# A change to a kernel

A Trainium2 kernel in Tile. Each change is traced through the code before it is run; then its result is given, and at the end why.

## The inputs

From the reference program:

~~~python
D_MODEL = 1024
BATCH = 1
SEQ = 1024
DEPTH = 1
FOX_HEADS = 8
FOX_HEAD_DIM = 64
FOX_WIDTH = FOX_HEADS * FOX_HEAD_DIM
Q_BLOCK = 128
FORGET_BIAS_INIT = 5.0
GMLP_GROUPS = 8
GMLP_GROUP_DIM = 64
GMLP_WIDTH = GMLP_GROUPS * GMLP_GROUP_DIM
GMLP_CHUNK = 128
N_EXPERTS = 32
TOP_K = 4
D_FF = D_MODEL
SWIGLU_LIMIT = 7.0
SWIGLU_ALPHA = 1.702
MOE_BLOCK = 128
PLE_DIM = 256
LN_EPS = 1e-5
DEEPNORM_ALPHA = (2.0 * DEPTH) ** 0.25
DEEPNORM_BETA = (8.0 * DEPTH) ** -0.25
OFF_Q = 0
OFF_K = OFF_Q + FOX_WIDTH
OFF_V = OFF_K + FOX_WIDTH
OFF_F = OFF_V + FOX_WIDTH
OFF_U = OFF_F + FOX_HEADS
OFF_GV = OFF_U + GMLP_WIDTH
OFF_GA = OFF_GV + GMLP_WIDTH
OFF_GB = OFF_GA + D_MODEL
D_IN_PROJ = OFF_GB + D_MODEL
SPLIT_POINTS = (OFF_K, OFF_V, OFF_F, OFF_U, OFF_GV, OFF_GA, OFF_GB)
kernel_name = 'hybrid_fox_gmlp_moe_block'
_first_inputs = setup_inputs
_narrow_inputs = setup_inputs
~~~

The reference program's inputs, by name, type and shape:

~~~text
x: float32 [1, 1024, 1024]
p: float32 [1, 1, 1024, 256]
w_in: float32 [1, 1024, 4616]
b_in: float32 [1, 4616]
gmlp_ln_g: float32 [1, 512]
gmlp_ln_b: float32 [1, 512]
w_spatial: float32 [1, 8, 128, 128]
b_spatial: float32 [1, 8, 128]
w_branch_a: float32 [1, 512, 1024]
w_branch_b: float32 [1, 512, 1024]
w_out: float32 [1, 1024, 1024]
b_out: float32 [1, 1024]
ln1_g: float32 [1, 1024]
ln1_b: float32 [1, 1024]
w_router: float32 [1, 1024, 32]
b_router: float32 [1, 32]
w_gate_up: float32 [1, 32, 1024, 2048]
b_gate_up: float32 [1, 32, 2048]
w_down: float32 [1, 32, 1024, 1024]
b_down: float32 [1, 32, 1024]
ln2_g: float32 [1, 1024]
ln2_b: float32 [1, 1024]
w_ple: float32 [1, 256, 1024]
w_ple_gate: float32 [1, 1024, 1024]
b_ple_gate: float32 [1, 1024]
ln3_g: float32 [1, 1024]
ln3_b: float32 [1, 1024]
~~~

## The kernel

This version passes the check below. Parts that the changes do not touch are left out, as marked.

~~~python
import math
from contextlib import ExitStack
import concourse.bass as bass
import concourse.tile as tile
from concourse import mybir
from concourse.bass import ds
from concourse._compat import with_exitstack
FT = mybir.dt.float32
F16 = mybir.dt.float16
BF = mybir.dt.bfloat16
I32 = mybir.dt.int32
U32 = mybir.dt.uint32
AF = mybir.ActivationFunctionType
OP = mybir.AluOpType
AX = mybir.AxisListType
ET = mybir.EngineType
P = 128
T = 1024
D = 1024
NB = T // P
KB = D // P
# ... lines 22 to 24 left out
ALPHA = 2.0 ** 0.25
# ... lines 26 to 29 left out
WIN = [120, 256, 232, 208, 192, 180, 176, 168, 164, 160, 156, 150, 144, 138, 134, 130, 128,
       128, 128, 126, 126, 126, 120, 120, 120, 112, 104, 104, 104, 98, 96, 90]
ORDER = [0, 30, 2, 27, 29, 5, 24, 31, 1, 28, 17, 4, 23, 16, 11, 10, 21, 12, 8, 20, 14, 3, 25, 18, 6, 19, 13, 7, 22, 15, 9, 26]
FULL = [0, 24, 27]
N_T8, N_T4, N_T2 = 15, 16, 4
class Pipe:
    def __init__(self):
        self.n, self.q = 0, {}
    def at(self, delay, f, *args):
        self.q.setdefault(self.n + delay, []).append((f, args))
    def first(self, delay, f, *args):
        self.q.setdefault(self.n + delay, []).insert(0, (f, args))
    def tick(self):
        self.n += 1
        for f, args in self.q.pop(self.n, []):
            f(*args)
    def drain(self):
        while self.q:
            self.tick()
class K:
# ... lines 50 to 54 left out
        self.ps = pool("ps", space=bass.MemoryType.PSUM)
    def t8(self, shape, dtype, name):
        return self.arena.tile(shape, dtype, tag="t8", name=name, bufs=N_T8)
# ... lines 58 to 64 left out
        return self.ps.tile(shape or [P, 512], FT, tag="bank", name="bank", bufs=8)
# ... lines 66 to 71 left out
    def stage(self, parts, cols=256, st=None):
        st = st or (self.t4 if cols <= 128 else self.t8)([P, KB, cols], FT, "stage")
        for sl, src in parts:
            self.nc.sync.dma_start(st[(slice(None), *sl) if isinstance(sl, tuple) else (slice(None), sl)], src)
        return st
    def unit(self, st, cols=256, u=None):
        u = u or (self.t4 if cols <= 128 else self.t8)([P, 2, KB, cols], F16, "unit")
        self.split(u[:, 0], u[:, 1], st, WS)
        return u
    def stage_half(self, src, kh, st=None):
        st = st or self.t8([P, KB // 2, 512], FT, "stage")
        self.nc.sync.dma_start(st, src[512 * kh:512 * kh + 512].rearrange("(k p) c -> p k c", p=P))
        return st
    def rsqrt(self, v, eng=None):
# ... lines 86 to 88 left out
        self.nc.vector.tensor_scalar(y.bitcast(I32), b, -1.0, 1597463007.0, op0=OP.mult, op1=OP.add)
# ... lines 90 to 96 left out
    def moments(self, x, n, eps=EPS, s=None):
# ... lines 98 to 105 left out
        nc.vector.tensor_scalar(v, m[:, 1:2], eps, None, op0=OP.add)
        return m[:, 0:1], self.rsqrt(v)
    def norm(self, x, n, g, b, eps=EPS, s=None, cut=1, then=None):
# ... lines 109 to 112 left out
        for h in range(cut):
            sl = slice(h * n // cut, (h + 1) * n // cut)
            nc.vector.scalar_tensor_tensor(x[:, sl], x[:, sl], mean, g[:, sl], op0=OP.subtract, op1=OP.mult)
            nc.vector.scalar_tensor_tensor(x[:, sl], x[:, sl], r, b[:, sl], op0=OP.mult, op1=OP.add)
# ... lines 117 to 151 left out
        nc.tensor.matmul(ps, lh, rh, start=b == 0, stop=False)
        nc.tensor.matmul(ps, lh, rl, start=False, stop=False)
        nc.tensor.matmul(ps, ll, rh, start=False, stop=b == n - 1)
# ... lines 155 to 169 left out
def pre(k, p):
# ... lines 171 to 173 left out
    xT = [[k.t8([P, 4, T], F16, "xT") for _ in range(2)] for _ in range(2)]
    xt = lambda sl: lambda b: tuple(xT[s][b // 4][:, b % 4, sl] for s in range(2))
    xs = {}
    def load_x(i):
        xs[i] = k.t4([P, D], FT, "xs")
# ... lines 179 to 203 left out
    units = {}
    put_x(0)
    put_x(1)
    units["v0"] = k.unit(st[0], 260)
    put_x(2)
    units["v1"] = k.unit(st[1], 260)
# ... lines 210 to 214 left out
    vh = k.t8([P, NB, 512], F16, "vh")
    vl = k.t8([P, NB, 512], F16, "vl")
    f = k.small([P, NB, H], FT, "f", 1)
    tok = lambda i: slice(i * P, (i + 1) * P)
    def v_tile(i):
        vf = k.t4([P, 520], FT, "vf")
        for s in range(2):
            ps = k.bank()[:, :260]
            three(nc, ps, KB, xt(tok(i)), pair(units[f"v{s}"]))
            sl = slice(s * 260, s * 260 + 260)
            nc.vector.scalar_tensor_tensor(vf[:, sl], bvf[:, sl], WS, ps, op0=OP.mult, op1=OP.add)
# ... lines 226 to 230 left out
    for i in range(NB):
        p.tick()
# ... lines 233 to 256 left out
        if i == 4:
            units["qk", 0] = k.unit(st.pop(0))
        if i == 6:
            units["g0"] = k.unit(st.pop(0))
# ... lines 261 to 266 left out
    def c1():
# ... lines 268 to 271 left out
        nc.vector.tensor_scalar(w8[3], w8[1], 1.0, -1.0, op0=OP.add, op1=OP.add)
# ... lines 273 to 278 left out
    def c2():
        cT = k.t4([H, T], FT, "cT")
        for h in range(2):
# ... lines 282 to 284 left out
            for j in range(4):
                i = 4 * h + j
                o, s = cT[:, i * P:(i + 1) * P], pc[:H, j * P:(j + 1) * P]
                if i:
                    nc.vector.tensor_scalar(o, s, cT[:, i * P - 1:i * P], None, op0=OP.add)
# ... lines 290 to 297 left out
    def qk_group(c, which, half):
        sl = slice(half * 512, half * 512 + 512)
        bias = bqk[:, 4 * which + c:4 * which + c + 1]
        def fin(ps):
            tmp = k.t2([P, 2, 512], F16, "qk_tmp")
            if half == 0 and which == 0:
                stacks[c] = [k.t4([P, 2, T], F16, "stack") for _ in range(3)]
            s = stacks[c]
            nc.scalar.activation(tmp[:, 0], ps, AF.Identity, bias=bias)
            nc.vector.scalar_tensor_tensor(tmp[:, 1], ps, bias, tmp[:, 0], op0=OP.add, op1=OP.subtract)
# ... lines 308 to 316 left out
        return pieces(nc, k.bank, KB, pair(units["qk", c], slice(which * P, which * P + P)), xt(sl),
                      lambda ps: p.at(1, fin, ps))
    qk_groups = lambda c: [g for w in range(2) for hf in range(2) for g in qk_group(c, w, hf)]
    sT = [k.t8([P, 4, T], F16, "sT") for _ in range(2)]
# ... lines 321 to 332 left out
    for n in range(4):
        p.tick()
        for g in qk_group(0, *divmod(n, 2)):
            g()
        if n < 3:
            units[("g1", "u0", "u1")[n]] = k.unit(st.pop(0))
# ... lines 339 to 343 left out
    def g_half(i, which):
# ... lines 345 to 347 left out
        ps = k.bank()
        for s in range(2):
            three(nc, ps[:, 256 * s:256 * s + 256], KB, xt(tok(i)), pair(units[("g0", "g1", "u0", "u1")[2 * which + s]]))
        dst, b = (vg[i], bg) if which == 0 else (ug[i], bu)
        def fin():
            nc.vector.scalar_tensor_tensor(dst, ps, 1.0 / WS, b, op0=OP.mult, op1=OP.add)
# ... lines 354 to 362 left out
    def g_spatial(i, vn):
        ps = k.bank()
# ... lines 365 to 368 left out
        def fin():
            nc.vector.scalar_tensor_tensor(
                s.rearrange("p (g d) -> p g d", g=8), ps.rearrange("p (g d) -> p g d", g=8),
                1.0 / (4.0 * WS), bsp[:, :, None].to_broadcast([P, 8, 64]), op0=OP.mult, op1=OP.add)
# ... lines 373 to 381 left out
    for i in range(NB):
        for which in range(2):
            p.tick()
            g_half(i, which)
        if i == 1:
            units["qk", 1] = k.unit(st.pop(0))
            st.append(qk_stage(2))
    aT = [k.t8([P, 4, T], F16, "aT") for _ in range(2)]
    crow, att = {}, {}
    def a_qk(h, i, q):
        c, hh = divmod(h, 2)
        if c not in crow:
            crow[c] = k.t8([P, 2, T], FT, "crow")
# ... lines 395 to 400 left out
        for b in range(0, n, 512):
# ... lines 402 to 409 left out
            nc.vector.tensor_tensor_reduce(
                out=lg[:, b:b + w], in0=ps[:, :w], in1=crow[c][:, hh, b:b + w], scale=-1.0 / QS,
                scalar=mx[:, 0:1] if b else 3e38, op0=OP.add, op1=OP.min,
# ... lines 413 to 433 left out
        ps = k.bank()[:, :64]
        sl = slice(h * 64, (h + 1) * 64)
# ... lines 436 to 453 left out
    for c in range(4):
        for j in range(NB):
            items += [(2 * c, NB - 1 - j), (2 * c + 1, j)]
        last.add(items[-1])
# ... lines 458 to 460 left out
    for n, it in enumerate(items):
# ... lines 462 to 467 left out
        if r == 2 and c < 2:
            units["qk", c + 2] = k.unit(st.pop(0))
# ... lines 470 to 473 left out
        if r == 2 and c == 2:
            tg = k.t8([P, 2, T], FT, "tga")
            gu = k.unit(st.pop(0))
# ... lines 477 to 480 left out
        q.tick()
        p.tick()
        a_qk(*it, q)
        for _ in range(2 if r < 3 else 1):
            if fill:
                fill.pop(0)()
    mT = [[k.t8([P, 4, T], F16, "mT") for _ in range(2)] for _ in range(2)]
# ... lines 488 to 497 left out
    def merge(j, half, tgs, pss):
        for n in range(2):
            nc.vector.scalar_tensor_tensor(tgs[n], tgs[n], 1.0, pss[n], op0=OP.add, op1=OP.mult)
        nc.vector.scalar_tensor_tensor(tgs[0], tgs[0], 1.0 / 16, tgs[1], op0=OP.mult, op1=OP.add)
        sl = slice(half * 512, half * 512 + 512)
# ... lines 503 to 505 left out
    def w_out(n):
        uo.append(k.unit(wo.pop(n)))
# ... lines 508 to 510 left out
    us = {0: [k.unit(s, P) for s in sts.pop(0)]}
    sts[1] = branch_stage(1)
    tgs = {}
    def gates(j, half):
        if j < 2:
            tgs[j, half] = [tga[j, half], k.t4([P, 512], FT, "tg")]
        else:
            t = k.t4([P, 2, 512], FT, "tg")
            tgs[j, half] = [t[:, 0], t[:, 1]]
            for g in gate_group(us[j][-3], 0, j, 0, half, tgs[j, half][0]):
                g()
            p.tick()
            q.tick()
        for g in gate_group(us[j][-2], 0, j, 1, half, tgs[j, half][1]):
            g()
    def branches(j, half):
        sl = slice(half * 512, half * 512 + 512)
        pss = []
        for src, b0 in ((aT, 0), (sT, 4)):
            pss.append(k.bank())
            three(nc, pss[-1], 4, lambda b: pair(us[j][-1])(b0 + b), lambda b: (src[0][:, b, sl], src[1][:, b, sl]))
        p.at(1, merge, j, half, tgs.pop((j, half)), pss)
    for j in range(KB + 1):
        for half in range(2):
            p.tick()
            q.tick()
            if j < KB:
                gates(j, half)
            if half == 0:
                if j + 1 < KB:
                    us[j + 1] = [k.unit(s, P) for s in sts.pop(j + 1)]
                    if j + 2 < KB:
                        sts[j + 2] = branch_stage(j + 2)
                elif j == KB:
                    w_out(3)
            elif j in (4, 5, 7):
                w_out(len(uo))
            p.tick()
            q.tick()
            if j == 1:
                q.drain()
            if j:
                branches(j - 1, half)
        us.pop(j - 1, None)
    p.tick()
    return mT, uo
GS = 2.0 ** 14
AS = 16.0 * GS
def row_halves(k, src, name):
    nc = k.nc
    t = k.t2([P, D], F16, name)
    r = k.t4([1, D], FT, "brow")
    s = 1024.0 / SEL
    nc.gpsimd.dma_start(r, src)
    nc.gpsimd.memset(t, 0.0)
    def fill():
        nc.scalar.activation(t[0:1], r, AF.Copy, scale=s)
        nc.vector.scalar_tensor_tensor(t[32:33], r, s, t[0:1], op0=OP.mult, op1=OP.subtract)
# ... lines 569 to 575 stand in the diff
    k.h1d = tc.dram_tile([T + 2 * P, D], FT, name="h1_dram")
    k.acc = tc.dram_tile([T + 2 * P, D], FT, name="acc_dram")
    bout, fill_bout = row_halves(k, a["b_out"], "bout")
    fill_bout()
    g1, b1 = (k.t4([P, D], FT, n) for n in ("g1", "b1"))
    k.row(g1, a["ln1_g"][0])
    k.row(b1, a["ln1_b"][0])
    wr = k.t2([P, KB, E], FT, "wr")
    nc.gpsimd.dma_start(wr, a["w_router"][0].rearrange("(k p) e -> p k e", p=P))
    br = c.tile([P, E], FT, name="br")
    k.row(br, a["b_router"][0])
    bd = k.t4([96, D], FT, "bd")
    for n in range(3):
        nc.gpsimd.dma_start(bd[32 * n:32 * n + 32], a["b_down"][0])
    bds = k.t4([96, D], F16, "bds")
    nc.scalar.activation(bds, bd, AF.Copy, scale=16.0)
    nc.vector.scalar_tensor_tensor(bds[64:96], bd[64:96], 16.0, bds[64:96], op0=OP.mult, op1=OP.subtract)
    iota = k.iota = c.tile([P, E], FT, name="iota")
    nc.gpsimd.iota(iota, pattern=[[1, E]], base=0, channel_multiplier=0, allow_small_or_imprecise_dtypes=True)
    iotap = k.iotap = c.tile([P, 1], FT, name="iotap")
    nc.gpsimd.iota(iotap, pattern=[[0, 1]], base=0, channel_multiplier=1, allow_small_or_imprecise_dtypes=True)
    k.iota1 = c.tile([P, 256], F16, name="iota1")
    nc.gpsimd.iota(k.iota1, pattern=[[1, 256]], base=1, channel_multiplier=0, allow_small_or_imprecise_dtypes=True)
    k.dummy = c.tile([P, 2], FT, name="dummy")
    for n in range(2):
        nc.vector.tensor_scalar(k.dummy[:, n:n + 1], iotap, float(T + P * n), None, op0=OP.add)
    ones = c.tile([P, P], F16, name="ones")
    nc.vector.memset(ones, 1.0)
    tris = c.tile([P, P], F16, name="tris")
    nc.gpsimd.affine_select(out=tris, in_=ones, compare_op=OP.is_gt, fill=0.0, base=0,
                            pattern=[[1, P]], channel_multiplier=-1)
    qrank = c.tile([E, E], FT, name="qrank")
    for q, (r, _) in enumerate(windows):
        nc.gpsimd.memset(qrank[:, q:q + 1], float(r))
    k.bias = c.tile([P, 16, E], FT, name="bias")
    half = lambda n, m: k.bias[:, n, :m // 2].bitcast(F16)
    keysub, kcsub, eq, diag = k.bias[:E, 0], k.bias[:E, 2, 0:1], k.bias[:E, 2, 1:2], half(1, E)[:E]
    mr1, place1, e1, g1c, e1g = half(6, NB), k.bias[:, 5, :NB], k.bias[:, 8], k.bias[:, 9, :NB], k.bias[:, 10]
    val1 = half(4, 4 * NB).rearrange("p (b v) -> p b v", v=4)
# ... lines 615 to 624 left out
    zero = k.t4([P, D], FT, "zero")
    nc.gpsimd.memset(zero, 0.0)
    for n in range(2):
        nc.gpsimd.dma_start(k.h1d[T + n * P:T + n * P + P, :], zero)
        nc.gpsimd.dma_start(k.acc[T + n * P:T + n * P + P, :], zero)
    W0 = windows[0][1]
# ... lines 631 to 633 left out
    h1 = {}
    def load(i):
        h1[i] = k.t4([P, D], FT, "h1")
        nc.sync.dma_start(h1[i], a["x"][0, i * P:(i + 1) * P, :])
    def mix(i, n2):
        ps = k.bank()
        sl = slice(n2 * 512, n2 * 512 + 512)
# ... lines 641 to 648 left out
        x = h1[i][:, sl]
        def fin():
            nc.vector.scalar_tensor_tensor(x, x, ALPHA * 4.0 * WS, ps, op0=OP.mult, op1=OP.add)
            if n2 and i + 1 < NB:
                k.norm(h1[i], D, g1, b1, EPS * (4.0 * WS) ** 2)
                nc.sync.dma_start(k.h1d[i * P:(i + 1) * P, :], h1[i])
                if i < NB - 2:
                    p.at(2, lambda: turned.append(turn(i)) or i < NB - 3 and p.at(1, lambda: logits(i, turned.pop(0))))
# ... lines 657 to 660 left out
    def last(n2, fin):
        x = h1[NB - 1]
# ... lines 663 to 666 left out
        if n2:
            k.norm(x, D, g1, b1, EPS * (4.0 * WS) ** 2, end[0], 2)
            nc.sync.dma_start(k.h1d[(NB - 1) * P:NB * P, :], x)
    end, turned = [], []
    def turn(i):
        t = k.t4([P, KB, P], FT, "h1T")
        for h in range(2):
            pt = k.bank()
            for j in range(4):
                b = 4 * h + j
                nc.tensor.transpose(pt[:, j * P:(j + 1) * P], h1[i][:, b * P:(b + 1) * P], k.identf)
            o, s = t[:, 4 * h:4 * h + 4], pt.rearrange("p (j t) -> p j t", j=4)
            if h and i < NB - 2:
                nc.vector.tensor_copy(o, s)
            else:
                nc.scalar.activation(o, s, AF.Copy)
        return t
    def logits(i, t):
        ps = k.bank()
        for b in range(KB):
            nc.tensor.matmul(ps[:, :E], t[:, b], wr[:, b], start=b == 0, stop=b == KB - 1)
        if i < NB - 3:
            p.at(1, choose, i, ps)
        return ps
    def choose(i, ps):
        lo = k.small([P, E], FT, "lo", 1)
        nc.vector.tensor_tensor(lo, ps[:, :E], br, op=OP.add)
        k.dump(f"lo{i}", lo)
        top, idx = k.small([P, 8], FT, "top"), k.small([P, 8], U32, "idx")
        nc.vector.max(top, lo)
        nc.vector.max_index(idx, top, lo)
        g4, idf, w = k.small([P, 4], FT, "g4"), k.small([P, 4], FT, "idf"), k.small([P, 2], FT, "gw")
        nc.vector.tensor_scalar(w[:, 0:1], top[:, 0:1], -1.0, None, op0=OP.mult)
        nc.scalar.activation(g4, top[:, 0:4], AF.Exp, bias=w[:, 0:1], accum_out=w[:, 1:2])
        nc.vector.tensor_copy(idf, idx[:, 0:4])
        eq = k.small([P, 4, E], FT, "eq", 1)
        nc.vector.tensor_tensor(eq, iota[:, None, :].to_broadcast([P, 4, E]),
                                idf[:, :, None].to_broadcast([P, 4, E]), op=OP.is_equal)
        nc.vector.reciprocal(w[:, 1:2], w[:, 1:2])
        nc.vector.tensor_scalar(g4, g4, w[:, 1:2], None, op0=OP.mult)
        nc.vector.tensor_tensor(eq, eq, g4[:, :, None].to_broadcast([P, 4, E]), op=OP.mult)
        nc.vector.tensor_reduce(out=G[:, i], in_=eq.rearrange("p f e -> p e f"), axis=AX.X, op=OP.add)
        if i == PICK_TILES - 1:
            gm1.append(chosen(PICK_TILES))
        if i < NB - 3:
            p.at(1, gates, i)
    def chosen(n):
        gm = k.small([P, NB, E], F16, "gm", 1)
        nc.vector.tensor_scalar(gm[:, :n], G[:, :n], 0.0, None, op0=OP.is_gt)
        return gm
    gm1 = []
    def gates(i):
        pg = k.bank()
        nc.tensor.transpose(pg[:E, :P], G[:, i], k.identf)
        sl = slice(i * P, (i + 1) * P)
        def fin():
            nc.scalar.activation(gst[0:32, sl], pg[:E, :P], AF.Copy, scale=GS)
            nc.scalar.activation(gst[64:96, sl], pg[:E, :P], AF.Copy, scale=GS)
# ... lines 725 to 744 stand in the diff
            nc.tensor.matmul(pcn[:E, :E], ones[:, :E], gm[:, b], start=b == 0, stop=b == n - 1)
        for b in range(n):
            nc.tensor.matmul(pcn[:E, E:E + 1], gm[:, b], ones[:, 0:1], start=b == 0, stop=b == n - 1)
        return pcn
    def ranks(pcn, ksub, csub):
        nc.vector.scalar_tensor_tensor(key, pcn[:E, :E], 32.0, ksub, op0=OP.mult, op1=OP.subtract)
        nc.vector.scalar_tensor_tensor(kcol[:, 0:1], pcn[:E, E:E + 1], 32.0, csub, op0=OP.mult, op1=OP.subtract)
        nc.vector.tensor_scalar(key, key, kcol[:, 0:1], None, op0=OP.is_gt, op1=OP.add, accum_out=rank)
    def pick1(pcn):
        ranks(pcn, iota[:E], iotap[:E])
        nc.vector.tensor_scalar(eq, rank, float(PICK), None, op0=OP.is_equal)
        nc.vector.tensor_scalar(diag, k.identf[:E, :E], eq, None, op0=OP.mult)
        pk = k.bank()
        nc.tensor.matmul(pk[:1, 64:65], iotap[:E], eq, start=True, stop=True)
        nc.tensor.matmul(pk[:, :E], ones[:E], diag, start=True, stop=True)
        nc.vector.tensor_copy(k.first, pk[:1, 64:65])
        nc.vector.tensor_copy(e1, pk[:, :E])
        nc.vector.scalar_tensor_tensor(keysub, pk[:E, :E], -65536.0, iota[:E], op0=OP.mult, op1=OP.add)
        nc.vector.scalar_tensor_tensor(kcsub, eq, -65536.0, iotap[:E], op0=OP.mult, op1=OP.add)
    def member(i0, i1):
        for i in range(i0, i1):
            nc.vector.scalar_tensor_tensor(e1g, G[:, i], 1.0, e1, op0=OP.mult, op1=OP.mult, accum_out=g1c[:, i:i + 1])
        nc.vector.tensor_scalar(mr1[:, i0:i1], g1c[:, i0:i1], 0.0, None, op0=OP.is_gt)
    def places(i0, i1):
        pf = k.bank()
        for i in range(i0, i1):
            for b in range(i):
                nc.tensor.matmul(pf[:, i:i + 1], ones, mr1[:, b:b + 1], start=b == 0, stop=False)
            nc.tensor.matmul(pf[:, i:i + 1], tris, mr1[:, i:i + 1], start=i == 0, stop=True)
        def fin():
            sl = slice(i0, i1)
            nc.vector.scalar_tensor_tensor(place1[:, sl], pf[:, sl], 1.0, mr1[:, sl], op0=OP.add, op1=OP.mult)
            for i in range(i0, i1):
                nc.vector.tensor_scalar(oh1[:, i], k.iota1[:, :W0], place1[:, i:i + 1], None, op0=OP.is_equal)
        return fin
    xps = []
    def spread(i, h):
        if not xps:
            xps.extend(k.bank() for _ in range(2))
        for j in range(4):
            b = 4 * h + j
            nc.tensor.matmul(xps[h][:, j * P:j * P + W0], h1[i][:, b * P:(b + 1) * P], oh1[:, i],
                             start=i == 0 and j == 0, stop=i == NB - 1, skip_group_check=True)
        if h:
            spreads.discard(i)
    spreads, todo = set(range(NB)), [(i, h) for i in range(NB) for h in range(2)]
    def more(n):
        for _ in range(n):
            spread(*todo.pop(0))
    bgu = k.t8([E, 2, D], FT, "bgu")
    nc.gpsimd.dma_start(bgu, a["b_gate_up"][0].rearrange("e (h c) -> e h c", h=2))
    starts = []
    load(0)
    load(1)
    for i in range(NB):
        for n2 in range(2):
            p.tick()
            if (i, n2) == (7, 1):
                ps = logits(NB - 3, turned.pop())
            mix(i, n2)
            if i + 2 < NB and n2:
                load(i + 2)
            if (i, n2) == (PICK_TILES + 2, 0):
                pcn = counts(PICK_TILES, gm1.pop())
            if (i, n2) == (PICK_TILES + 2, 1):
                pick1(pcn)
                yield
            if (i, n2) == (7, 0):
# ... lines 813 to 820 stand in the diff
            starts.pop(0)()
    yield
    choose(NB - 3, ps)
    p.tick()
    t = turn(NB - 2)
    more(SPREAD[0])
    gates(NB - 3)
    ps = logits(NB - 2, t)
    more(SPREAD[1])
    p.tick()
    choose(NB - 2, ps)
    member(5, 7)
    t = turn(NB - 1)
    more(SPREAD[2])
    ps = logits(NB - 1, t)
    places(5, 7)()
    more(14 - sum(SPREAD))
    choose(NB - 1, ps)
    member(7, 8)
    gm = chosen(NB)
# ... lines 841 to 846 stand in the diff
    nc.vector.tensor_copy(cnt[:, 0:1], pcn[:E, E:E + 1])
    nc.vector.tensor_copy(cnt[:, 1:2], iotap[:E])
    perm, perm2 = c.tile([E, E], FT, name="perm"), c.tile([64, E], F16, name="perm2")
    nc.vector.tensor_scalar(perm, qrank, rank, None, op0=OP.is_equal)
    yield xps, oh1
    po = k.bank()
    nc.tensor.matmul(po[:1, :E], iotap[:E], perm, start=True, stop=True)
    k.order = c.tile([1, E], I32, name="order")
    nc.tensor.matmul(po[:E, 64:66], perm, cnt, start=True, stop=True)
    nc.vector.tensor_copy(k.order, po[:1, :E])
    gates(NB - 2)
    gates(NB - 1)
    k.rcnt = c.tile([E, 2], FT, name="rcnt")
    yield
    nc.vector.tensor_copy(k.rcnt, po[:E, 64:66])
    nc.vector.tensor_copy(perm2[:E], perm)
    nc.vector.tensor_copy(perm2[E:], perm)
    p.tick()
    k.split(val1[:, :, 2], val1[:, :, 3], g1c, GS)
    yield lambda b: val1[:, b]
    k.dump("order", k.order)
    k.dump("rcnt", k.rcnt)
    pr = k.bank()
    prv = pr[:, :NB * E].rearrange("p (b e) -> p b e", b=NB)
    for b in range(NB):
        nc.tensor.matmul(prv[:, b], gst[0:64, b * P:(b + 1) * P], perm2, start=True, stop=True)
    k.place = c.tile([P, NB, E], FT, name="place")
    mr = k.small([P, NB, E], F16, "gm", 1)
    nc.vector.tensor_scalar(mr, prv, 0.0, None, op0=OP.is_gt)
    k.split(k.val[:, :, 2], k.val[:, :, 3], prv, 1.0)
    def turns():
        pp = k.bank()
        ppv = pp[:, :NB * E].rearrange("p (b e) -> p b e", b=NB)
        for b in range(NB):
            for b2 in range(b):
                nc.tensor.matmul(ppv[:, b], ones, mr[:, b2], start=b2 == 0, stop=False)
            nc.tensor.matmul(ppv[:, b], tris, mr[:, b], start=b == 0, stop=True)
        nc.vector.scalar_tensor_tensor(k.place, ppv, 1.0, mr, op0=OP.add, op1=OP.mult)
        k.dump("place", k.place)
# ... lines 886 to 893 left out
    def rest():
        return overflow(k, [w for _, w in windows], ones, tris)
    pbs = []
    yield rest, turns, step, biases
N_OVER = 64
def overflow(k, windows, ones, tris):
    tc, nc, c = k.tc, k.nc, k.const
    wrow = c.tile([1, E], FT, name="wrow")
    for r, w in enumerate(windows):
# ... lines 903 to 905 left out
    yield
    ps = k.bank()
    nc.tensor.matmul(ps[:E, 0:1], wrow, one, start=True, stop=True)
    yield
    first = c.tile([E, NB], FT, name="first")
    nc.gpsimd.iota(first, pattern=[[P, NB]], base=0, channel_multiplier=0, allow_small_or_imprecise_dtypes=True)
    nc.vector.tensor_scalar(first, first, ps[:E, 0:1], None, op0=OP.add)
    act, num, n16 = c.tile([E, NB], FT, name="act"), c.tile([E, 1], FT, name="num"), c.tile([E, 1], F16, name="n16")
    nc.vector.tensor_scalar(act, first, k.rcnt[:, 0:1], None, op0=OP.is_lt, op1=OP.add, accum_out=num)
    nc.vector.tensor_copy(n16, num)
    yield
    nc.tensor.matmul(ps[:E, 4:5], tris[:E, :E], n16, start=True, stop=True)
    nc.tensor.matmul(ps[:1, 8:9], n16, ones[:E, 0:1], start=True, stop=True)
    yield
# ... lines 920 to 922 left out
    nc.vector.tensor_scalar(num2, k.iota1[:E, :NB], ps[:E, 4:5], None, op0=OP.add)
# ... lines 924 to 932 left out
    yield
# ... lines 934 to 936 left out
    yield
# ... lines 938 to 940 left out
    k.over_f = tc.dram_tile([N_OVER, 4], FT, name="over_f_dram")
    k.over_i = tc.dram_tile([N_OVER, 4], I32, name="over_i_dram")
    nc.gpsimd.dma_start(k.over_f, tf)
    nc.gpsimd.dma_start(k.over_i, ti)
YS = WS * 16.0
SIG7 = 1.0 / (1.0 + math.exp(-1.702 * 7.0))
def moe(k, windows, m, p):
    tc, nc, a = k.tc, k.nc, k.a
    wgu, wdn = a["w_gate_up"][0], a["w_down"][0]
    k.gscale = k.const.tile([P, 2], FT, name="gscale")
    nc.vector.memset(k.gscale[:, 0:1], AS / (GS * YS))
    nc.vector.memset(k.gscale[:, 1:2], AS / GS)
    R = len(windows)
    float32 = {q for q, (r, w) in enumerate(windows) if r in FULL and w <= P}
    full = lambda r: r in float32
    windows = {q: w for q, (_, w) in enumerate(windows)}
    bias_of = lambda r, n: k.bias[:, n, r:r + 1] if r != OVER else k.obias[:, n:n + 1]
    reg = {}
    pipe = Pipe()
    def expert(r):
        if r not in reg:
            reg[r] = nc.values_load(k.order[0:1, r:r + 1] if r else k.first, engines=[ET.SP], min_val=0, max_val=E - 1)
        return reg[r]
    def weights(kind, e, u, st=None):
        c0 = 512 * (u // 2) + (D if kind == "u" else 0)
        if kind in "xp":
            st = k.t8([P, KB // 2, 512], FT, "stage")
            if kind == "x":
                o, w = st.rearrange("p (k a) c -> p k (a c)", k=2), a["w_ple"][0].rearrange("(k p) c -> p k c", p=P)
            else:
                o, w = st.rearrange("p a (b c) -> p (a b) c", b=2), a["p"][0, 0].rearrange("(i p) c -> p i c", p=P)
            nc.sync.dma_start(o, w)
            return st
        if kind == "w":
            w = a["w_ple_gate"][0][:, c0:c0 + 512]
        else:
            w = (wdn if kind == "d" else wgu)[ds(e, 1), :, c0:c0 + 512].rearrange("o k c -> (o k) c")
        return k.stage_half(w, u % 2, st)
    seq = []
# ... lines 980 to 987 stand in the diff
    staged, units, seen = {}, {}, set()
    def stage(n, wait=False):
        if n < len(loads) and n not in seen:
            seen.add(n)
            kind, r, u = loads[n]
            st = None
            if wait:
                st = k.t8([P, KB // 2, 512], FT, "stage")
                nc.gpsimd.memset(st[0:1, 0, 0:1], 0.0)
            staged[n] = weights(kind, expert(r) if r < R else None, u, st)
    def high(n):
        if n < len(loads):
            if loads[n][0] == "p" or loads[n][0] == "d" and full(loads[n][1]):
                units[loads[n]] = staged.pop(n)
                return
            units[loads[n]] = k.t8([P, 2, KB // 2, 512], F16, "unit")
            nc.scalar.activation(units[loads[n]][:, 0], staged[n], AF.Copy, scale=WS)
    def low(n, part=None):
        if 0 <= n < len(loads):
            if n in staged:
                u = units[loads[n]]
                sl = slice(0, 4) if part is None else slice(2 * part, 2 * part + 2)
                nc.vector.scalar_tensor_tensor(u[:, 1, sl], staged[n][:, sl], WS, u[:, 0, sl], op0=OP.mult, op1=OP.subtract)
                if part == 0:
# ... lines 1012 to 1017 stand in the diff
    def onehot(r, place):
        W = windows[r]
        oh = k.t4([P, NB, 256], F16, "oh")
        for b in range(NB):
            nc.vector.tensor_scalar(oh[:, b, :W], k.iota1[:, :W], place(b), None, op0=OP.is_equal)
        return oh
    def pick(r, oh, val):
        out = []
        for w0, n in win(r):
            ps = k.bank()
            for b in range(NB):
                nc.tensor.matmul(ps[:n, :4], oh[:, b, w0:w0 + n], val(b), start=b == 0, stop=b == NB - 1)
            t = k.small([P, 4], FT, "slot_t", 4)
            nc.vector.tensor_copy(t[:n], ps[:n, :4])
            out.append(t)
        return out
    def gather(r, ts, move=True):
        for (w0, n), t in zip(win(r), ts):
            i, g = k.small([P, 1], I32, "slot_i", 10), k.small([P, 1], FT, "slot_g", 10)
            w = k.small([P, 1], FT, "slot_w")
            dummy = k.dummy[:n, w0 // P:w0 // P + 1]
            nc.vector.scalar_tensor_tensor(w[:n], t[:n, 1:2], dummy, t[:n, 0:1], op0=OP.mult, op1=OP.subtract)
            nc.vector.tensor_tensor(i[:n], dummy, w[:n], op=OP.subtract)
            nc.vector.scalar_tensor_tensor(g[:n], t[:n, 2:3], t[:n, 3:4], k.gscale[:n, full(r):full(r) + 1], op0=OP.add, op1=OP.mult)
            idx[r, w0], gate[r, w0] = i, g
            if not move:
                continue
            x = k.t4([P, D], FT, "xg")
            nc.gpsimd.indirect_dma_start(out=x[:n], out_offset=None, in_=k.h1d,
                                         in_offset=bass.IndirectOffsetOnAxis(ap=i[:n, :1], axis=0))
            xg[r, w0] = x
    def find(r, p, soon=False):
        if r >= R:
            return
        oh = onehot(r, lambda b: k.place[:, b, r:r + 1])
        def second():
            ts = pick(r, oh, lambda b: k.val[:, b, :, r])
            if soon:
                gather(r, ts)
# ... lines 1057 to 1059 left out
    def turn(r, w0, n, h, p):
        if r not in xgT:
            xgT[r] = k.t8([P, 2, KB, 256], F16, "xgT")
        t, x = xgT[r], xg[r, w0]
        pt = k.bank()
        for j in range(4):
            b = 4 * h + j
            nc.tensor.transpose(pt[:, j * P:j * P + n], x[:n, b * P:(b + 1) * P], k.identf[:n, :n])
        src = pt.rearrange("p (j t) -> p j t", j=4)[:, :, :n]
        hi, lo = (t[:, s, 4 * h:4 * h + 4, w0:w0 + n] for s in range(2))
        def fin():
            nc.scalar.activation(hi, src, AF.Copy, scale=16.0)
            nc.vector.scalar_tensor_tensor(lo, src, 16.0, hi, op0=OP.mult, op1=OP.subtract)
        p.at(1, fin)
    sums = {}
    def chunks(kind, r, u):
        if u % 2 == 0:
            n = 4 if windows[r] <= P else 2
            sums[kind, r, u // 2] = [k.bank([P, n, 512 // n]) for _ in range(4 // n)]
        return sums[kind, r, u // 2] if u % 2 == 0 else sums.pop((kind, r, u // 2))
    def columns(r, u, un, x, banks):
        W, n = windows[r], 4 // len(banks)
# ... lines 1082 to 1090 left out
    def s1(kind, r, u, p):
        un = units.pop((kind, r, u))
# ... lines 1093 to 1097 left out
    def take(kind, r, v, banks, p):
        W, n = windows[r], 4 // len(banks)
        if kind == "g":
            zs[r] = [k.t4([P, 4, 256], FT, "z") for _ in range(2)]
# ... lines 1102 to 1107 left out
        z = zs.pop(r)
        if v == 0:
            hT[r] = k.t8([P, KB, 256], FT, "hT") if full(r) else k.t8([P, 2, KB, 256], F16, "hT")
        for i in range(2):
            p.at(i + 1, glu, r, 2 * v + i, z[i][:, :, :W], p)
    def glu(r, u, z, p):
        W = windows[r]
# ... lines 1115 to 1127 left out
    def put(r, w0, n, half, ps):
        if (r, w0) not in ys:
            ys[r, w0] = k.t4([P, D], FT, "y")
        y = ys[r, w0]
        sl = slice(half * 512, half * 512 + 512)
        nc.scalar.activation(y[:n, sl], ps[:n], AF.Copy, scale=gate[r, w0][:n])
        if half:
            nc.gpsimd.memset(spacer, 0.0)
            st = nc.gpsimd.indirect_dma_start(
                out=k.acc, out_offset=bass.IndirectOffsetOnAxis(ap=idx[r, w0][:n, :1], axis=0),
                in_=y[:n], in_offset=None, compute_op=OP.add)
# ... lines 1139 to 1142 left out
    def s2(r, u, p):
        W = windows[r]
        un, h = units.pop(("d", r, u)), hT[r]
# ... lines 1146 to 1148 left out
        if W <= P:
            if kh == 0:
                yps[r, u // 2] = k.bank()
            ps = yps[r, u // 2] if kh == 0 else yps.pop((r, u // 2))
# ... lines 1153 to 1168 left out
        yt = [k.t2([P, 2, 256], FT, "yt") for _ in range(2)]
# ... lines 1170 to 1173 left out
                    nc.tensor.transpose(pt[:n, c * P:c * P + P], yt[c // 2][:, c % 2, w0:w0 + n], k.identf)
                p.at(1, put, r, w0, n, u // 2, pt)
        def out():
            for i in range(2):
                nc.scalar.activation(yt[i][:, :, :W], banks[i][:, :, :W], AF.Copy)
        p.at(1, out)
        p.at(3, back)
    ple = {}
    def ple_turns():
        st = units.pop(("p", R, 0)).rearrange("p a (b c) -> p (a b) c", b=2)
        ple["p"] = k.t8([P, 2, 2, T], F16, "pT")
        for i in range(0, NB, 2):
            pt = k.bank()
            for j in range(4):
                nc.tensor.transpose(pt[:, j * P:(j + 1) * P], st[:, i + j // 2, (j % 2) * P:(j % 2 + 1) * P], k.identf)
            pt = pt.rearrange("p (i k t) -> p k i t", i=2, k=2)
            sl = slice(i * P, (i + 2) * P)
            hi, lo = (ple["p"][:, s, :, sl].rearrange("p k (i t) -> p k i t", i=2) for s in range(2))
            def fin(hi=hi, lo=lo, pt=pt):
                for kk in range(2):
                    k.split(hi[:, kk], lo[:, kk], pt[:, kk], 16.0)
            pipe.at(1, fin)
    def ple_tile(i, h):
        if i % 2 == 0 and h == 0:
            ple[i] = k.t8([P, 2, D], FT, "ple")
            k.pl += [ple[i][:, 0], ple[i][:, 1]]
        ps = k.bank()
        u = units["x", R, 0]
        three(nc, ps, 2, pair(ple["p"], slice(i * P, (i + 1) * P)), lambda b: tuple(u[:, s, 2 * b + h] for s in range(2)))
        pipe.at(1, nc.scalar.activation, k.pl[i][:, h * 512:(h + 1) * 512], ps, AF.Copy, 0.0, 1.0 / (16.0 * WS))
    k.pl = []
    ple_tiles = [(i, h) for i in range(NB) for h in range(2)]
    next(m)
    for n in range(N_FIRST[0]):
        stage(n)
    next(m)
    for n in range(N_FIRST[0], N_FIRST[1]):
        stage(n)
    for n in range(2):
# ... lines 1213 to 1220 stand in the diff
        if h:
            next(m)
        k.split(*(xgT[0][:, s, 4 * h:4 * h + 4, :W] for s in range(2)), src, 16.0)
    high(2)
    low(1)
    val = next(m)
    oh = k.t4([P, NB, 256], F16, "oh")
    for n in range(3, LEAD):
        high(n)
    nc.scalar.activation(oh[:, :, :W], oh1, AF.Copy)
    for n, (kind, r, u) in enumerate(seq):
        pipe.tick()
        if n + LEAD < len(seq):
            high(n + LEAD)
        if n == 2:
            low(4)
        if n > 1 and n + LEAD - 1 < len(seq):
            low(n + LEAD - 1)
        elif n == 0:
            low(2)
        if n >= 30:
            next(over, None)
        if n == len(seq) - 8:
            fill_bg = post_rows(k)
        if kind == "p":
            ple_turns()
        elif kind == "d":
# ... lines 1248 to 1255 stand in the diff
                rest, turns, step, biases = next(m)
            if n == 1:
                biases("g", 0)
                turns()
                find(1, pipe, True)
                gather(0, pick(0, oh, val), False)
                over = rest()
                low(3)
            if n in (3, 5, 7):
                biases(kind, u // 2)
            if n == 4:
# ... lines 1267 to 1291 stand in the diff
        ti, tf = k.small([1, 4], I32, "over_i", 1), k.small([P, 4], FT, "over_f", 1)
        nc.sync.dma_start(ti, k.over_i[ds(it, 1), :])
        nc.sync.dma_start(tf, k.over_f[ds(it, 1), :].to_broadcast([P, 4]))
        e = nc.values_load(ti[0:1, 0:1], engines=[ET.SP], min_val=0, max_val=E - 1)
        sel = k.small([P, E], FT, "over_s", 1)
        nc.vector.tensor_scalar(sel, k.iota, tf[:, 1:2], None, op0=OP.is_equal)
        def choose(out, src, m):
            t = k.t4([P, m, E], FT, "over_p")
            nc.vector.tensor_tensor(t, src, sel[:, None, :].to_broadcast([P, m, E]), op=OP.mult)
            nc.vector.tensor_reduce(out=out, in_=t, axis=AX.X, op=OP.add)
        place, val = k.small([P, NB], FT, "over_pl", 1), k.small([P, NB, 4], F16, "over_v", 1)
        choose(place, k.place, NB)
        nc.vector.tensor_scalar(place, place, tf[:, 2:3], None, op0=OP.subtract)
        nc.vector.tensor_copy(val[:, :, 0:2], k.val[:, :, 0:2, 0])
        for h in range(2, 4):
            half = k.small([P, NB], FT, "over_h", 1)
            choose(half, k.val[:, :, h], NB)
            nc.vector.tensor_copy(val[:, :, h], half)
        k.obias = k.small([P, 16], FT, "over_b", 1)
        choose(k.obias, k.bias, 16)
        p = Pipe()
        oh = onehot(OVER, lambda b: place[:, b:b + 1])
        gather(OVER, pick(OVER, oh, lambda b: val[:, b]))
        for h in range(2):
            turn(OVER, 0, P, h, p)
            p.tick()
        k.osig = k.t2([P, 2, 256], FT, "sig")
        st = [k.t8([P, KB // 2, 512], FT, "stage") for _ in range(2)]
        un = [k.t8([P, 2, KB // 2, 512], F16, "unit") for _ in range(2)]
        for m, (kind, u) in enumerate([(x, 2 * v + kh) for v in range(2) for x in "gu" for kh in range(2)]
                                      + [("d", u) for u in range(4)]):
            units[kind, OVER, u] = k.unit(weights(kind, e, u, st[m % 2]), 256, un[m % 2])
            if kind == "d":
                p.drain()
                s2(OVER, u, p)
            else:
# ... lines 1328 to 1334 stand in the diff
            if n % 2:
                pipe.tick()
        pipe.drain()
        del units["x", R, 0]
    return us, more
LEAD, N_AHEAD, N_FIRST = 4, 6, (4, 8)
OVER = "over"
def post_rows(k):
    k.bg, fill = row_halves(k, k.a["b_ple_gate"], "bg")
    k.rows = {}
    for n in ("ln2_g", "ln2_b", "ln3_g", "ln3_b"):
        k.rows[n] = k.t4([P, D], FT, n)
        k.row(k.rows[n], k.a[n][0])
    return fill
def post(k, us, more, p):
    nc, rows = k.nc, k.rows
    h2, hs, pl, zs = {}, {}, k.pl, {}
    def load(i):
        h2[i] = k.t4([P, D], FT, "h2")
        nc.sync.dma_start(h2[i], k.acc[i * P:(i + 1) * P, :])
    su, me, sq, va, y, t = (k.small([P, 2], FT, f"pn{c}", 1) for c in range(6))
    eps, bits = k.small([P, 2], FT, "pn_e", 1), k.small([P, 2], I32, "pn_b", 1)
    halves = k.small([P, 2], FT, "pn_h", 1)
    nc.vector.memset(eps[:, 0:1], EPS * AS * AS)
    nc.vector.memset(eps[:, 1:2], EPS)
    def total(x):
        nc.scalar.activation(k.t2([P, D], F16, "junk"), x, AF.Copy, scale=1.0 / AS, accum_out=su[:, 0:1])
    def means(two, three):
        if two:
            nc.vector.tensor_scalar(me[:, 0:1], su[:, 0:1], -AS / D, None, op0=OP.mult)
        if three:
            nc.vector.tensor_tensor(su[:, 1:2], halves[:, 0:1], halves[:, 1:2], op=OP.add)
            nc.vector.tensor_scalar(me[:, 1:2], su[:, 1:2], -1.0 / D, None, op0=OP.mult)
    def square(c, x):
        nc.scalar.activation(k.t2([P, D], F16, "junk"), x, AF.Square, bias=me[:, c:c + 1], accum_out=sq[:, c:c + 1])
    def rsqrts(two, three):
        c = slice(0 if two else 1, 2 if three else 1)
        v, r, w, b = va[:, c], y[:, c], t[:, c], bits[:, c]
        nc.vector.scalar_tensor_tensor(v, sq[:, c], 1.0 / D, eps[:, c], op0=OP.mult, op1=OP.add)
        nc.vector.tensor_scalar(b, v.bitcast(I32), 1, None, op0=OP.logical_shift_right)
        nc.vector.tensor_scalar(r.bitcast(I32), b, -1.0, 1597463007.0, op0=OP.mult, op1=OP.add)
# ... lines 1376 to 1386 left out
    def apply(x, n, m, r):
        nc.vector.scalar_tensor_tensor(x, x, m, rows[n + "_g"], op0=OP.add, op1=OP.mult)
        nc.vector.scalar_tensor_tensor(x, x, r, rows[n + "_b"], op0=OP.mult, op1=OP.add)
    def turn(i, h):
        if h == 0:
            hs[i] = k.t4([P, 2, KB, P], F16, "h2T")
        pt = k.bank()
        for j in range(4):
            b = 4 * h + j
            nc.tensor.transpose(pt[:, j * P:(j + 1) * P], h2[i][:, b * P:(b + 1) * P], k.identf)
        pt = pt.rearrange("p (j t) -> p j t", j=4)
        k.split(hs[i][:, 0, 4 * h:4 * h + 4], hs[i][:, 1, 4 * h:4 * h + 4], pt, 4.0)
    def gate(i, n2):
        if n2 == 0:
            zs[i] = k.t4([P, D], FT, "zg")
        z, t = zs[i], hs[i]
        ps = k.bank()
        sl = slice(n2 * 512, n2 * 512 + 512)
        for b in range(KB):
            (hh, hl), (wh, wl) = (t[:, s, b] for s in range(2)), pair(us[2 * n2 + b // 4])(b % 4)
# ... lines 1407 to 1410 left out
        def fin():
            nc.scalar.activation(z[:, sl], ps, AF.Sigmoid, scale=1.0 / (4.0 * WS))
            nc.vector.tensor_tensor(z[:, sl], z[:, sl], pl[i][:, sl], op=OP.mult)
            nc.vector.scalar_tensor_tensor(z[:, sl], h2[i][:, sl], ALPHA, z[:, sl], op0=OP.mult, op1=OP.add,
# ... lines 1415 to 1423 left out
    for i in range(2):
        k.norm(h2[i], D, rows["ln2_g"], rows["ln2_b"], EPS * AS * AS, None, 1 if i else 2)
        if i == 0:
            for h in range(2):
                turn(i, h)
    fin, done = None, {}
    def finish(i):
        r, m = done.pop(i)
        z = zs.pop(i)
        apply(z, "ln3", m, r[:, 1:2])
        nc.gpsimd.dma_start(k.out[0, i * P:(i + 1) * P, :], z)
    for i in range(NB):
# ... lines 1436 to 1444 left out
        if i + 1 < NB:
            for h in range(2):
                turn(i + 1, h)
# ... lines 1448 to 1463 left out
    z = zs.pop(NB - 1)
    k.norm(z, D, rows["ln3_g"], rows["ln3_b"], EPS, end, 2, lambda h: nc.sync.dma_start(
        k.out[0, (NB - 1) * P:, 512 * h:512 * h + 512], z[:, 512 * h:512 * h + 512]))
@with_exitstack
def block_kernel(ctx: ExitStack, tc: tile.TileContext, a: dict, out: bass.AP, dbg=None, phases=9, windows=None):
    ctx.enter_context(tc.manual_schedule())
    k = K(ctx, tc, a, out, dbg)
    windows = [(r, (windows or WIN)[r]) for r in ORDER]
    p = Pipe()
    mT, uo = pre(k, p)
    if phases > 1:
        m = mid(k, mT, uo, windows, p)
    if phases > 2:
        us, more = moe(k, windows, m, p)
    if phases > 3:
        post(k, us, more, p)
# ... lines 1480 to 1482 left out
def kernel(**inputs):
# ... lines 1484 to 1492 left out
    out = nc.dram_tensor("out_0_dram", (1, T, D), FT, kind="ExternalOutput").ap()
# ... lines 1494 to 1497 left out
~~~

## The check

Each version is built for the chip and then run in the instruction-level simulator with its race detector on. The run must end, and the outputs must be finite and agree with the reference within bounds. A version can fail by a data race, a semaphore race, a deadlock, NaN or inf, wrong values, a read of memory that it has not written, or a refusal by the build. The simulator fills memory that was never written with NaN and refuses most reads of bytes that still belong to an earlier tile. Tile gives a tile its slot at its first write; tiles of one tag take their slots in the order in which the code first writes them, while other ready work may be reordered; a deadlock over slots is found when the kernel is built.

## Change 1, to the kernel above

~~~diff
--- before.py
+++ after.py
@@ -569,7 +569,7 @@
     return t, fill
 def w_out_stage(k, n):
     return k.stage([(slice(0, KB), k.a["w_out"][0][:, 256 * n:256 * n + 256].rearrange("(k p) c -> p k c", p=P))])
-SPREAD = (2, 5, 2)
+SPREAD = (2, 6, 2)
 def mid(k, mT, uo, windows, p):
     tc, nc, a = k.tc, k.nc, k.a
     c = k.const
@@ -725,20 +725,15 @@
             nc.vector.scalar_tensor_tensor(gst[32:64, sl], pg[:E, :P], GS, gst[0:32, sl], op0=OP.mult, op1=OP.subtract)
         p.at(1, fin)
         p.at(2, starts.append, lambda: start(i))
-    accs = {}
     def start(i):
-        if i in spreads:
-            if i % 2 == 0:
-                accs[i // 2] = k.t8([P, 2, D], FT, "acc_t")
-            o = accs[i // 2][:, i % 2]
-        else:
-            o = h1[i]
+        assert i not in spreads
+        t = h1.pop(i)
         for h in range(2):
             ps = k.bank()
             sl = slice(h * 512, h * 512 + 512)
             nc.tensor.matmul(ps, gst[:, i * P:(i + 1) * P], bds[:, sl], start=True, stop=True)
-            p.at(1, nc.vector.scalar_tensor_tensor, o[:, sl], h1[i][:, sl], ALPHA * AS, ps, OP.mult, OP.add)
-        p.at(2, nc.gpsimd.dma_start, k.acc[i * P:(i + 1) * P, :], o)
+            p.at(1, nc.vector.scalar_tensor_tensor, t[:, sl], t[:, sl], ALPHA * AS, ps, OP.mult, OP.add)
+        p.at(2, nc.gpsimd.dma_start, k.acc[i * P:(i + 1) * P, :], t)
     def counts(n, gm):
         pcn = k.bank()
         for b in range(n):
@@ -813,8 +808,6 @@
                 member(0, 5)
             if (i, n2) == (7, 1):
                 places(0, 5)()
-            if starts and i < 7:
-                starts.pop(0)()
     def step():
         p.tick()
         if starts:
@@ -841,6 +834,7 @@
     k.dump("G", G)
     yield
     places(7, 8)()
+    yield
     more(2)
     pcn = counts(NB, gm)
     ranks(pcn, keysub, kcsub)
@@ -980,8 +974,10 @@
     for r in range(R):
         for u in range(2):
             seq += [(x, r, 2 * u + kh) for x in "gu" for kh in range(2)]
-            if r and u == (0 if r == R - 1 else 1):
+            if r > 1 and u == (0 if r == R - 1 else 1):
                 seq += [("d", r - 1, n) for n in range(4)]
+        if r == 0:
+            seq += [("d", 0, n) for n in (0, 2, 1, 3)]
     seq[-6:-6] = [("x", R, 0), ("p", R, 0)]
     seq += [("d", R - 1, n) for n in (0, 2, 1, 3)]
     loads = seq + [("w", R, u) for u in range(4)]
@@ -1012,6 +1008,9 @@
                     return
                 del staged[n]
             stage(n + N_AHEAD)
+    def convert(n):
+        high(n)
+        low(n)
     def win(r):
         return [(w0, min(P, windows[r] - w0)) for w0 in range(0, windows[r], P)]
     idx, gate, xg, xgT, hT, ys = {}, {}, {}, {}, {}, {}
@@ -1213,8 +1212,9 @@
         high(n)
     next(m)
     low(0, 0)
+    next(m)
+    low(0, 1)
     (xps, oh1), W = next(m), windows[0]
-    low(0, 1)
     xgT[0] = k.t8([P, 2, KB, 256], F16, "xgT")
     for h, pt in enumerate(xps):
         src = pt.rearrange("p (j t) -> p j t", j=4)[:, :, :W]
@@ -1248,8 +1248,13 @@
             if (r, u) == (R - 1, 1):
                 for _ in range(2):
                     ple_tile(*ple_tiles.pop(0))
+            if r in (0, R - 1) and u == 1:
                 pipe.drain()
+            if (r, u) == (R - 1, 1):
+                convert(len(seq))
             s2(r, u, pipe)
+            if r == 0 and u in (1, 3):
+                turn(1, 0, windows[1], u // 2, pipe)
         elif kind != "x":
             s1(kind, r, u, pipe)
             if n == 0:
@@ -1267,25 +1272,21 @@
                 find(2, pipe)
             if r and (kind, u) == ("g", 2):
                 find(r + 2, pipe)
-            if u >= 2 and r + 1 < R:
+            if r and u >= 2 and r + 1 < R:
                 i = 2 * (kind == "u") + u - 2
                 ws = win(r + 1)
                 if i % 2 < len(ws):
                     turn(r + 1, *ws[i % 2], i // 2, pipe)
-        if 6 <= n < 14:
+        if n < 14:
             step()
         if n == 14:
             p.drain()
-    pipe.tick()
-    for n in range(len(seq), len(loads)):
-        high(n)
-        low(n)
-        if len(ple_tiles) > 8:
-            for _ in range(2):
-                ple_tile(*ple_tiles.pop(0))
+    for _ in range(3):
         pipe.tick()
+        for _ in range(2):
+            ple_tile(*ple_tiles.pop(0))
+    convert(len(seq) + 1)
     pipe.drain()
-    us = [units.pop(("w", R, u)) for u in range(4)]
     windows[OVER] = P
     n = nc.values_load(k.n_over[0:1, 0:1], min_val=0, max_val=N_OVER)
     with tc.For_i(0, n, 1) as it:
@@ -1328,7 +1329,11 @@
                 s1(kind, OVER, u, p)
                 p.tick()
         p.drain()
+    us = []
     def more():
+        for n in range(2, 4):
+            convert(len(seq) + n)
+        us.extend(units.pop(("w", R, u)) for u in range(4))
         fill_bg()
         for n, t in enumerate(ple_tiles):
             ple_tile(*t)
~~~

### Trace

1. The hunks in order.
   - `SPREAD` goes from (2, 5, 2) to (2, 6, 2).
   - `start(i)` loses the `acc_t` tile (tag t8). It pops `h1[i]` (t4), writes it in place and sends it to `k.acc`.
   - The loop of `mid` no longer runs `starts`.
   - `mid` gains a bare `yield` after `places(7, 8)()`.
   - `seq` puts the four `d` loads of expert 0 right after its own g/u loads, in order 0, 2, 1, 3.
   - `convert(n)` is added.
   - `moe` gains a `next(m)`, with `low(0, 1)` after it and before `xps`.
   - `d` entries of r=0 get a drain at u=1, and `turn(1, ...)` at u=1 and 3. `convert(len(seq))` runs at (R-1, 1).
   - Turns at u >= 2 are skipped for r=0, and `step()` runs for n < 14.
   - The tail converts w1 before the overflow loop. `more()` converts w2 and w3 and fills `us`.

2. SPREAD: does a spread read `oh1[:, i]` before it is written? `todo` holds 16 pairs. Calls of 2, 6 and 2 give 10, which is i = 0..4 with both halves; `places(0, 5)()` wrote those. `places(5, 7)()` comes next, then `more(14 - 10)` = 4 takes i = 5, 6. After `places(7, 8)()`, `more(2)` takes i = 7. The sum is 16. `start` is true only at i = 0, j = 0 of each bank, so the accumulation bits are cleared once per bank.

3. `assert i not in spreads`: starts are now popped only in `step()`, which is received at n == 0 by `rest, turns, step, biases = next(m)`. By then all 16 spreads have run and `spreads` is empty. `h1.pop(i)` has no later reader: `mix`, `turn`, `last` and `spread` all ran inside `mid`. The in-place write follows the reads by the PE spreads and by the DMA into `k.h1d`, accesses to one tile, whose dependencies are tracked.

4. Generator pairing. The yields of `mid` are: pick1; end of loop; after the dump of G; the new one; `xps, oh1`; after `k.rcnt`; the val lambda; `rest, ...`. The nexts of `moe` are: first, second, the one before `low(0, 0)`, the new one, the `xps` one, the one under `if h`, `val`, and n == 0. That is eight against eight, and each unpacking meets its tuple. `low(0, 0)` returns before the delete and `low(0, 1)` finishes the unit and stages load 6, already seen.

5. Do the 14 steps send out every start in time? `gates(6)` and `gates(7)` are followed by one `p.tick()` in `mid`, which runs their `fin`; the tick of step 0 appends start(6) and start(7). Steps 0..7 pop starts 0..7. Start(7) runs at n = 7, its DVE writes at step 8, and its DMA to `k.acc` at step 9. The first scatter-add of expert 0 needs `half` 1, which is entry d3 at n = 11, with `put` at that point or later. Code order therefore keeps initialisation before accumulation. The Trainium skill's DMA page warns that a write landing inside an accumulate is lost unless the earlier DMA's semaphore is waited for; both go through the tracked tile `k.acc`. Lines 1139 to 1142 after the scatter are left out.

6. Seq by number: g/u of expert 0 at 0..7, d0 at 8..11, expert 1 at 12..19, expert 2 at 20..27, d1 at 28..31. With r = 1 excluded by `r > 1`, each expert still has one set of four. The window of expert 0 is 120 and its rank 0 is in FULL, so `high` moves the staged fp32 tile into `units`. `low` finds no staged entry but still calls `stage(n + 6)`, so staging continues.

7. Is `hT[0]` written when d0 reads it? Entry 8 (kh 0) and entry 9 (kh 0, other half) read blocks 0..3, which come from v = 0. Their last weights are consumed at n = 3, and `glu` is queued at +1 and +2 from `take`; five ticks separate n = 3 from n = 8. The inner delays of `take` and `glu` are left out. Entry 10 (kh 1) needs v = 1, finished at n = 7, and the new `pipe.drain()` at (0, 1) runs everything queued before `s2`. `yps` opens two banks at 8 and 9 and closes them at 10 and 11, each with its own key.

8. `turn(1, 0, windows[1], u // 2)`: ORDER[1] is 30 and WIN[30] is 96, so there is one window. `find(1, pipe, True)` was queued at n = 1, and its `second` has run by the drain at 10, so `xg[1, 0]` exists. Halves 0 and 1 are turned at n = 10 and 11; `fin` of the second runs at the tick of n = 12, before `s1("g", 1, 0)`. Expert 2's turns start at n = 16. Its `find(2, pipe)`, at n == 4, has run by then too.

9. `gate[0, 0]` and `idx[0, 0]` come from `gather(0, ..., False)` at n = 1, before any `put`. The biases of expert 0 remain at n = 1, 3, 5, 7.

10. Tag t4, 16 slots. At n = 1 the live set is eight h1, bds, the r=0 onehot, the onehot of find(1) and two z: 13. xg then makes 14 at most, and h1 tiles leave from step 2 on. At n = 4, six h1, bds, one onehot, two z and xg give 11, plus up to two xg of expert 2. The y of expert 0 comes after the h1 tiles have gone. It fits.

11. Tag t8, 15 slots. Around n = 4: stages 8..13 (6), units 4..7 (4, load 8 sharing its stage tile), xgT[0], hT[0], bgu: 13. xgT[1] now appears at n = 10, after xgT[0] and bgu are finished, and `acc_t` is gone. At n = L-2: stages of w (4), w0 unit, two d units, hT, pT, x unit, ple[0]: 11. In the overflow loop: w0, w1 and two staged tiles (4), ple (2), pT, x, and st 2, un 2, xgT, hT (6): 14. In `more()` two new units need slots after those six are done.

12. PSUM: each start holds two banks until the next step's tick. At n = 1, beside them stand one sum bank, `pp`, the pick bank and the bias banks. The lines of `biases` are left out; with up to two banks the count is 7 of 8. All consumers are DVE or ACT instructions queued ahead of reuse.

13. Tail: w loads L..L+3 are staged by `low(L-6)`..`low(L-3)`, the last at n = L-6. `convert(L)` at L-2 and `convert(L+1)` after the loop find them. ple tiles: 2 + 3·2 = 8 taken, eight left, as when the old loop stopped at 8. `convert(L+2)` and `convert(L+3)` in `more()` write units before `us.extend` pops all four. `us` is the same list object `post` holds; `gate` is its only printed reader. The call of `more()` is left out, but `fill_bg` and the last ple tiles also live there, so the gate already needs it first.

14. Weighing: no step reached a fault. The riskiest new access is the early scatter-add of expert 0 beside the initialising writes of `k.acc`, closed by `if n < 14: step()` placing the last such DMA at n = 9 before the scatter at n >= 11. Next is the early read of `hT[0]`, closed by `pipe.drain()` for v = 1 and by five ticks for v = 0. Remaining doubt lies in left-out delays and bank counts. The forecast is a pass.

Verdict before the run: it passes the check (chance of passing: 83 in 100).

### Result

The version passed the check. It also gave the right result on a Trainium2 chip.

## Why change 1 passed

A near version read memory that it had not written, or went out of bounds:

~~~text
RuntimeError: Attempt to read data for sbuf tensor hT_8720 (id: 718) accessed memory that's potentially conflicting with
  - unit_8349 (line 57, id: 695)
~~~

From that version to this one:

~~~diff
--- before.py
+++ after.py
@@ -1249,5 +1249,7 @@
                 for _ in range(2):
                     ple_tile(*ple_tiles.pop(0))
+            if r in (0, R - 1) and u == 1:
                 pipe.drain()
+            if (r, u) == (R - 1, 1):
                 convert(len(seq))
             s2(r, u, pipe)
~~~

The most breakable place is expert 0's down projection, moved right behind its own gate/up loads. `seq` puts g/u at 0 to 7 and `d` units 0, 2, 1, 3 at 8 to 11. Units 0 and 2 read the v = 0 half of `hT[0]`, whose weights end at n = 3, so five ticks precede n = 8. Unit 1 at n = 10 is the first to need the v = 1 half, whose weights end at n = 7. Only three ticks lie between, and the chain through `take`, `p.at(i + 1, glu, ...)` and the left-out body of `glu` still has writes of that half queued in `pipe`, as the failure of the near version shows. The line `if r in (0, R - 1) and u == 1:` with `pipe.drain()` runs that queue before `s2`, so every `hT[0]` write precedes the read in code order.

The near version drained only for r = R - 1. Its message says `hT_8720` was read over bytes of `unit_8349`, a tile from line 57, the `t8` allocator. `hT` and `unit` share that tag. The v = 0 writes had given `hT` its slot, and at least part of its other half still held the old unit. The message does not name the expert or entry; likely it is entry 10 of expert 0, since the only line that differs in effect is this drain. The rule, from the check, is that most reads of bytes still belonging to an earlier tile are refused. Tile can order a read after a write only if the write stands earlier in the code.

The trace in hindsight. Step 7 decided it: it named the v = 1 half, finished at n = 7, and closed its read at entry 10 with the new `pipe.drain()`. The near run confirms that this line is needed. Step 14 ranked the scatter-add into `k.acc` above it, but still listed the `hT[0]` read and the same closing line. The pass settles the doubts that rested on left-out lines: whether five ticks suffice for the v = 0 half (step 7), the lines after the scatter-add (step 5), and the bank count with `biases` (step 12). It also supports the slot counts of steps 10 and 11, and the call of `more()` in step 13.

To carry over. When a consumer is moved closer to a producer whose writes sit in a software delay queue, count the ticks from the last producing entry to the first read of each part of the tile, and find the drain that covers any part where the ticks fall short.
